# Adaptive-norm network mixing attention, Fourier, pooling, retention, gated recurrence and feed-forward

A Trainium2 kernel in Tile, and a series of changes to it. Each change is traced through the code, then its result is given.

The kernel keeps activations as [128, 512] tiles, those of the context as [128, 256], and multiplies them with weights that are split into a rounded high part and a low remainder, accumulating the products in PSUM. In `first_norm` the modulation rows are formed in `rowp` by `mm0`, copied and transposed to columns by `finish0`, and turned into gains and shifts for two channel tiles per block. Meanwhile the mean squares of `x` and of the context `xc` go through a matmul with `ones` and through `rstd`, and `scaled(k)` and `ctx_norm(k)` produce the normalised pairs that `emit` and `emit_ctx` feed to the first projections. ScalarE does the activations and copies, VectorE and GpSimd the elementwise work, and the SP queue most of the loads. Tracked data dependences and the limited slots of each tag order the engines; the PSUM tags "g", "s" and "m" have 3, 2 and 1 slots.

## The inputs

The reference program's inputs, by name, type and shape:

~~~text
x: float32 [1, 512, 1024]
c: float32 [1, 1024]
ctx: float32 [1, 256, 1024]
c_ctx: float32 [1024]
norm_g: float32 [2, 1024]
w_mod: float32 [2, 1024, 3072]
b_mod: float32 [2, 3072]
w_in: float32 [2, 1024, 3072]
w_fourier: float32 [2, 4, 64, 64]
w_pool: float32 [2, 4, 64, 64]
pool_scale: float32 [2, 256]
qk_norm_g: float32 [2, 2, 64]
lam_vecs: float32 [2, 4, 64]
subln_g: float32 [2, 128]
w_out: float32 [2, 1024, 1024]
c_2: float32 [1, 1024]
w_in_2: float32 [2, 1024, 4096]
w_out_2: float32 [2, 1024, 1024]
ret_norm_w_2: float32 [2, 512]
hgrn_norm_w_2: float32 [2, 512]
hgrn_lb_logits_2: float32 [2, 512]
norm1_w_2: float32 [2, 1024]
norm2_w_2: float32 [2, 1024]
ada_w_2: float32 [2, 1024, 6144]
ada_b_2: float32 [2, 6144]
w_gate_2: float32 [2, 1024, 2816]
w_val_2: float32 [2, 1024, 2816]
conv_w_2: float32 [2, 3, 2816]
conv_b_2: float32 [2, 2816]
w_down_2: float32 [2, 2816, 1024]
final_norm_w_2: float32 [1024]
~~~

## The kernel

This version passes the check below. Parts that the changes do not touch are left out, as marked.

~~~python
import math
from contextlib import ExitStack, contextmanager
from itertools import chain, islice
import numpy as np
import concourse.bass as bass
import concourse.tile as tile
from concourse import mybir
from concourse._compat import with_exitstack
F32 = mybir.dt.float32
F32R = mybir.dt.float32r
BF16 = mybir.dt.bfloat16
U8 = mybir.dt.uint8
AF = mybir.ActivationFunctionType
ALU = mybir.AluOpType
AX = mybir.AxisListType
P = 128
D = 1024
KT = 8
T = 512
C = 256
DFF = 2816
NF = DFF // P
EPS = 1e-6
HEADS = 4
def r32(ap):
    return ap.bitcast(F32)
@with_exitstack
def tile_model(ctx: ExitStack, tc: tile.TileContext, a: dict, out: bass.AP, dbg=None):
    nc = tc.nc
    dbg = dbg or {}
    cp = ctx.enter_context(tc.tile_pool(name="const", bufs=1))
    wp = ctx.enter_context(tc.tile_pool(name="w", bufs=1))
    xp = ctx.enter_context(tc.tile_pool(name="x", bufs=1))
    dp = ctx.enter_context(tc.tile_pool(name="dram", bufs=1, space=bass.MemoryType.DRAM))
    act1 = ExitStack()
    pools = [act1.enter_context(tc.tile_pool(name="act", bufs=1))]
    sub = [None]
    psp = [act1.enter_context(tc.tile_pool(name="ps", bufs=1, space=bass.MemoryType.PSUM))]
    PSB = {"g": 3, "s": 2, "m": 1}
    HOME = {}
    uid = [0]
    TW = {"ta": (T, 3), "tk": (T, 3), "tf": (T + 16, 4), "rs": (16, 12)}
    HOME["rs"] = cp
    for tag in ("y", "hh", "hl", "ta"):
        HOME[tag] = xp
    for tag in ("kl", "kc", "qd", "qc", "qs", "tk", "dt", "e", "of", "sm", "mx", "vl", "vc", "yh", "yl", "ych", "ycl", "xo",
                "y2h", "y2l", "tg"):
        HOME[tag] = sub
    ALL, HA, HB = slice(0, T), slice(0, T // 2), slice(T // 2, T)
    def sb(tag, shape, dt=F32, bufs=1, pool=None):
        uid[0] += 1
        pool = pool or HOME.get(tag) or pools[-1]
        if pool is sub:
            pool = sub[0]
        return pool.tile(shape, dt, name=f"{tag}_{uid[0]}", tag=tag, bufs=bufs)
    def pt(tag, n=512):
        uid[0] += 1
        w = 1024 if tag == "s" else 512
        return psp[0].tile([P, w], F32, name=f"{tag}_{uid[0]}", tag=tag, bufs=PSB[tag])[:, :n]
    def const(name, dt=F32, pool=None, eng=None):
        t = (pool or cp).tile(list(a[name].shape), dt, name=f"c_{name}")
        (eng or nc.gpsimd).dma_start(t, a[name])
        return t
    def tap(name, t):
        if name in dbg:
            nc.gpsimd.dma_start(dbg[name], t)
    act = nc.scalar.activation
    V = nc.vector
    G = nc.gpsimd
    PE = nc.tensor
    nc.scalar.preload_act_table_set("natural_log_exp_and_others")
    PE_, DVE_, ACT_, POOL_ = [g.engine for g in (nc.tensor, nc.vector, nc.scalar, nc.gpsimd)]
    anchor = {}
    def tails(*engs):
        ins = nc.cur_bb.bb.instructions
        return {g: next((i for i in reversed(ins) if i.engine == g), None) for g in engs}
    @contextmanager
    def pinned(*engs, chained=True, behind=None):
# ... lines 79 to 83 left out
        for i in ins[start:]:
            if i.engine in prev:
                if prev[i.engine] is not None:
                    tc.add_manual_dep(i, prev[i.engine].name,
# ... lines 88 to 90 left out
    eps_c = cp.tile([P, 1], F32, name="eps_c")
    V.memset(eps_c, EPS)
    neps_c = cp.tile([P, 1], F32, name="neps_c")
    V.memset(neps_c, -0.5 * EPS)
    one_c = cp.tile([P, 1], F32, name="one_c")
    V.memset(one_c, 1.0)
    ones = cp.tile([P, P], F32, name="ones")
    V.memset(ones, 1.0)
    ident = const("ident")
    class Weights:
        def __init__(self):
            self.src = []
            self.raw = {}
            self.hl = {}
            self.nd = 0
            self.ns = 0
        def add(self, dram, k):
            self.src.append((dram, k))
        def load(self, n):
            while self.nd < min(n, len(self.src)):
                dram, k = self.src[self.nd]
                t = sb("wr", [P, KT, P], F32, 2, wp)
                nc.sync.dma_start(t[:, :k], dram)
                self.raw[self.nd] = t
                self.nd += 1
        def split(self, n):
            while self.ns < min(n, len(self.src)):
                k = self.src[self.ns][1]
                raw = self.raw.pop(self.ns)
                lo = sb("wl", [P, KT, P], F32R, 3, wp)
                hi = sb("wh", [P, KT, P], F32R, 3, wp)
                act(hi[:, :k], raw[:, :k], AF.Copy)
                V.tensor_tensor(out=lo[:, :k], in0=raw[:, :k], in1=r32(hi[:, :k]), op=ALU.subtract)
                self.hl[self.ns] = (hi, lo)
                self.ns += 1
        def get(self, i, ahead=2):
            self.load(i + 2 + ahead)
            self.split(i + 1 + ahead)
            return self.hl.pop(i)
    W = Weights()
    wi = [0]
    def next_w(ahead=2):
        i = wi[0]
        wi[0] += 1
        return W.get(i, ahead)
    def mm3(o, whi, wlo, xhi, xlo, start, stop):
        PE.matmul(o, whi, xhi, start=start, stop=False)
        PE.matmul(o, whi, xlo, start=False, stop=False)
        PE.matmul(o, wlo, xhi, start=False, stop=stop)
    def gemm(o, w, hs, sl=None, k0=0, kn=KT, first=True, last=True, w0=0):
        hi, lo = w
        if sl is not None:
            o = o[:, sl]
        for k in range(kn):
            xh, xl = hs[k0 + k]
            if sl is not None:
                xh, xl = xh[:, sl], xl[:, sl]
            mm3(o, hi[:, w0 + k], lo[:, w0 + k], xh, xl, first and k == 0, last and k == kn - 1)
    def tok_step(tiles, w, j, ks):
        whi, wlo = [t.rearrange("p a b -> p (a b)").rearrange("p (k n) -> p k n", n=2 * P) for t in w]
        for o, hx, b0 in tiles:
            for b in range(2):
                sl = slice((b0 + b) * P, (b0 + b + 1) * P)
                ob = o[:, b * 2 * P:(b + 1) * 2 * P]
                for k in ks:
                    xh, xl = hx[4 * j + k]
                    fst, lst = j == b == k == 0, j == b == 1 and k == 3
                    PE.matmul(ob, xh[:, sl], whi[:, k], start=fst, stop=False, skip_group_check=True)
                    PE.matmul(ob, xh[:, sl], wlo[:, k], start=False, stop=False, skip_group_check=True)
                    PE.matmul(ob, xl[:, sl], whi[:, k], start=False, stop=lst, skip_group_check=True)
    def gemm_tok(tiles, ws=None):
        for j in range(2):
            tok_step(tiles, next_w() if ws is None else ws[j], j, range(4))
    def tmp(tag, n=T):
        return sb(tag, [P, TW[tag][0]], F32, TW[tag][1])[:, :n]
    def rstd(psum, n, scale, tag="ta", r0=None):
        u = tmp(tag, n)
        act(u, psum, AF.Ln, bias=eps_c, scale=scale)
        v = tmp(tag, n)
        act(v, psum, AF.Identity, bias=neps_c, scale=-0.5 * scale)
        r0 = tmp(tag, n) if r0 is None else r0
        act(r0, u, AF.Exp, scale=-0.5)
        act(u, r0, AF.Square)
        V.tensor_tensor(out=v, in0=v, in1=u, op=ALU.mult)
        V.scalar_tensor_tensor(out=r0, in0=v, scalar=1.5, in1=r0, op0=ALU.add, op1=ALU.mult)
        return r0
    def split(dst_hi, dst_lo, src):
        act(dst_hi, src, AF.Copy)
        V.tensor_tensor(out=dst_lo, in0=src, in1=r32(dst_hi), op=ALU.subtract)
    acc = [None, None]
    NT = [("ta", "tf")]
    def stat_add(i, xk, k, sl, eng=None):
        n = sl.stop - sl.start
        if k == 0:
            acc[i] = sb("acc", [P, T], F32, 1, cp) if i == 0 else tmp("tf", C)
            act(acc[i][:, sl], xk[:, sl], AF.Square)
            return None
        s = tmp("ta", n)
        act(s, xk[:, sl], AF.Square)
        if k == KT - 1:
            return s
        (eng or (G if k < KT - 3 else V)).tensor_tensor(out=acc[i][:, sl], in0=acc[i][:, sl], in1=s, op=ALU.add)
    def stats(i, sl, last):
        n = sl.stop - sl.start
        sq = pt("m", n)
        PE.matmul(sq, ones, acc[i][:, sl], start=True, stop=False)
        PE.matmul(sq, ones, last, start=False, stop=True)
        return rstd(sq, n, 1.0 / D, "ta", sb("rn", [P, C], F32, 2, cp))
    def norm_tiles(tag, w):
        return [(sb(tag + "h", [P, w], F32R, KT), sb(tag + "l", [P, w], F32R, KT)) for _ in range(KT)]
    def norm_apply(hs, xs, A, sh, r, sl):
        n = sl.stop - sl.start
        for k in range(KT):
            hh, hl = hs[k]
            t = tmp(NT[0][k % 2], n)
            V.scalar_tensor_tensor(out=t, in0=xs[k][:, sl], scalar=A[:, k:k + 1], in1=r, op0=ALU.mult, op1=ALU.mult)
            act(hh[:, sl], t, AF.Identity, bias=sh[:, k:k + 1])
            V.scalar_tensor_tensor(out=hl[:, sl], in0=t, scalar=sh[:, k:k + 1], in1=r32(hh[:, sl]), op0=ALU.add, op1=ALU.subtract)
    def norm_scaled(hk, xk, A, sh, k):
        hh, hl = hk
        act(hh, xk, AF.Identity, scale=A, bias=sh)
        t = tmp(NT[0][k % 2])
        V.tensor_scalar(out=t, in0=xk, scalar1=A, scalar2=sh, op0=ALU.mult, op1=ALU.add)
        V.tensor_tensor(out=hl, in0=t, in1=r32(hh), op=ALU.subtract)
    def heads(n, hs, mid):
        res = [(next_w(2 - j), pt("g")) for j in range(n)]
        for h, sl in enumerate((HA, HB)):
            mid(h)
            for w, o in res:
                gemm(o, w, hs, sl)
        return res
    def heads_of(parts, mid):
        for h, sl in enumerate((HA, HB)):
            mid(h)
            for f in parts:
                f(sl)
# ... lines 227 to 246 left out
    def bcast_silu(j, i, t=None):
        t = sb("cb", [P, T], F32, 2, cp) if t is None else t
        nc.sync.dma_start(t, a["cvec"][j:j + 1, i * T:(i + 1) * T].to_broadcast([P, T]))
        e = sb("gr", [P, T], F32, 2, wp)
        act(e, t, AF.Exp, scale=-1.0)
        act(e, e, AF.Ln, bias=one_c)
        act(e, e, AF.Exp, scale=-1.0)
        V.tensor_tensor(out=t, in0=t, in1=e, op=ALU.mult)
        return t
    def gemv(wt, m, i, targets):
        t = sb("gr", [P, T], F32, 2, wp)
        nc.sync.dma_start(t, wt[:, i * T:(i + 1) * T])
        for cb, dst in targets:
            s = sb("gs", [P, T], BF16, 1, wp)
            V.scalar_tensor_tensor(out=s, in0=t, scalar=1.0, in1=cb, op0=ALU.mult, op1=ALU.mult,
                                   accum_out=dst[:, i, m:m + 1])
    def mod_finish(mod, b, c0, c1):
        V.tensor_tensor(out=mod[:, 0, c0:c1], in0=mod[:, 0, c0:c1], in1=mod[:, 1, c0:c1], op=ALU.add)
        V.tensor_tensor(out=mod[:, 0, c0:c1], in0=mod[:, 0, c0:c1], in1=b[:, c0:c1], op=ALU.add)
        return mod[:, 0]
    def gain(mod, col, g):
        t = sb("gain", [P, KT], F32, 4, cp)
        V.scalar_tensor_tensor(out=t, in0=mod[:, col:col + KT], scalar=1.0, in1=g, op0=ALU.add, op1=ALU.mult)
        return t
# ... lines 271 to 290 left out
    def make_mod(l):
        mods[l] = (sb("mod", [P, 2, 24], F32, 2, cp), sb("modc", [P, 2, 24], F32, 2, cp))
# ... lines 293 to 296 left out
            def load():
                cbs[:] = [bcast_silu(0, i), bcast_silu(1, i)]
            for j, (l, m) in enumerate([(0, m) for m in range(16, 24)] + [(1, m) for m in range(16)]):
                def go():
                    if j == 0:
                        load()
                    gemv(a["w_mod"][l, m], m, i, [(cbs[0], mods[l][0]), (cbs[1], mods[l][1])])
                yield go
    def gemv_gate1():
        cb = [bcast_silu(0, 0), bcast_silu(0, 1)]
        for m in range(16, 24):
            def go():
                for i in range(2):
                    gemv(a["w_mod"][1, m], m, i, [(cb[i], mods[1][0])])
            yield go
    def gemv_b2(l):
        cb = [bcast_silu(2, 0), bcast_silu(2, 1)]
        for m in range(48):
            def go():
                for i in range(2):
                    gemv(a["ada_w_2"][l, m], m, i, [(cb[i], mods2[l])])
            yield go
    bg = [iter(())]
    def background(n):
        for _ in range(n):
            g = next(bg[0], None)
            if g is None:
                return
            with pinned(chained=False, behind=anchor):
                g()
    sub_stack = [ExitStack()]
    def open_sub(name):
        sub_stack[0].close()
        sub_stack[0] = ExitStack()
        if name:
            sub[0] = sub_stack[0].enter_context(tc.tile_pool(name=name, bufs=1))
    make_mod(0)
    m0 = sb("m0", [P, 2, KT, 2], F32, 1, cp)
    gain0 = sb("gain0", [P, KT, 2], F32, 1, cp)
    x, xc, clast = [], [], [None]
    def load_x(src, k, n=T):
        t = sb("y", [P, T], F32, KT, xp) if n == T else sb("yc", [P, C], F32, KT)
        nc.sync.dma_start(t, src[:, k])
        return t
    def first_norm(hs, hc, emit, emit_ctx):
        open_sub("first")
        ccol = sb("cv", [P, 2, KT], F32, 2, sub[0])
        nc.sync.dma_start(ccol, a["ccol"])
        csig = sb("cv", [P, 2, KT], F32, 2, sub[0])
        act(csig, ccol, AF.Exp, scale=-1.0)
        act(csig, csig, AF.Ln, bias=one_c)
        act(csig, csig, AF.Exp, scale=-1.0)
        c2 = sb("c2", [P, KT, 2], F32, 1, sub[0])
        V.tensor_tensor(out=c2.rearrange("p k c -> p c k"), in0=ccol, in1=csig, op=ALU.mult)
        c4 = sb("c4", [P, KT, 4], F32R, 1, sub[0])
        act(c4[:, :, 0:2], c2, AF.Copy)
        V.tensor_tensor(out=c4[:, :, 2:4], in0=c2, in1=r32(c4[:, :, 0:2]), op=ALU.subtract)
        bias0 = bmod[:, 0, 0:16].rearrange("p (t k) -> p t k", t=2)[:, ::-1]
        raws, rc = {}, [None]
        rowp = pt("s", 1024)
        def load_raw(j, qs):
            for q in qs:
                raws[j, q] = sb("raw", [P, 4, 2 * P], F32, 6, sub[0])
                nc.sync.dma_start(raws[j, q].rearrange("p a b -> p (a b)"), a["w_mod_n"][4 * j + q].rearrange("p a b -> p (a b)"))
        def split0(j, q, eng=None):
            hi = sb("rhi", [P, 4, 2 * P], F32R, 4, sub[0])
            lo = sb("rlo", [P, 4, 2 * P], F32R, 4, sub[0])
            act(hi, raws[j, q], AF.Copy)
            (eng or (V if q else G)).tensor_tensor(out=lo, in0=raws[j, q], in1=r32(hi), op=ALU.subtract)
            raws[j, q] = hi, lo
        def mm0(j, q):
            h = q % 2
            o = rowp[0:4, j % 2 * T + q // 2 * 2 * P:j % 2 * T + (q // 2 + 1) * 2 * P]
            for k in range(4):
                fst, lst = h == k == 0, h == 1 and k == 3
                if isinstance(raws[j, q], tuple):
                    hi, lo = raws[j, q]
                    PE.matmul(o, c4[:, 4 * h + k], hi[:, k], start=fst, stop=False)
                    PE.matmul(o, c4[:, 4 * h + k], lo[:, k], start=False, stop=lst)
                else:
                    PE.matmul(o, r32(c4[:, 4 * h + k]), raws[j, q][:, k], start=fst, stop=lst)
        def finish0(j):
            n = 4
            rows = sb("rows", [P, T], F32, 2, sub[0])
            act(rows[0:n], rowp[0:n, j % 2 * T:(j % 2 + 1) * T], AF.Copy)
            cols = pt("m", 4 * n)
            for q in range(4):
                PE.transpose(cols[:, q * n:(q + 1) * n], rows[0:n, q * P:(q + 1) * P], ident[0:n, 0:n])
            c3 = cols.rearrange("p (t m c) -> p t m c", t=2, m=2)
            ks = slice(2 * j, 2 * j + 2)
            dst = m0[:, :, ks]
            bv = bias0[:, :, ks].rearrange("p t (m o) -> p t m o", o=1).to_broadcast([P, 2, 2, 2])
            V.tensor_tensor(out=dst, in0=c3[:, :, :, 0:2], in1=bv, op=ALU.add)
            V.tensor_tensor(out=dst, in0=c3[:, :, :, 2:4], in1=dst, op=ALU.add)
            V.scalar_tensor_tensor(out=gain0[:, ks], in0=m0[:, 0, ks], scalar=1.0,
                                   in1=ng1[:, 0, ks].rearrange("p (m o) -> p m o", o=1).to_broadcast([P, 2, 2]), op0=ALU.add, op1=ALU.mult)
        def scaled(k):
            norm_scaled(hs[k], x[k], gain0[:, k, 0:1], m0[:, 1, k, 0:1], k)
        def scaled(k):
            norm_scaled(hs[k], x[k], gain0[:, k, 0:1], m0[:, 1, k, 0:1], k)
        def square_sum(xs, n):
            sq = pt("m", n)
            for k in range(KT):
                s = tmp("ta", n)
                act(s, xs[k], AF.Square)
                PE.matmul(sq, ones, s, start=(k == 0), stop=(k == KT - 1))
            return sq
        def scaled(k):
            norm_scaled(hs[k], x[k], gain0[:, k, 0:1], m0[:, 1, k, 0:1], k)
        def ctx_norm(k):
            hh, hl = hc[k]
            t = tmp("tf", C)
            G.tensor_tensor(out=t, in0=xc[k], in1=rc[0], op=ALU.mult)
            act(hh, t, AF.Identity, scale=gain0[:, k, 1:2], bias=m0[:, 1, k, 1:2])
            act(t, t, AF.Identity, scale=gain0[:, k, 1:2], bias=m0[:, 1, k, 1:2])
            G.tensor_tensor(out=hl, in0=t, in1=r32(hh), op=ALU.subtract)
        def apply_r(k, eng):
            eng.tensor_tensor(out=x[k], in0=x[k], in1=r, op=ALU.mult)
        def ctx_sum(k):
            s = sb("cs", [P, C], F32, 2, sub[0])
            G.tensor_tensor(out=s if k else acc_c, in0=xc[k], in1=xc[k], op=ALU.mult)
            if k:
                G.tensor_tensor(out=acc_c, in0=acc_c, in1=s, op=ALU.add)
        x.extend(load_x(a["xT"], k) for k in range(KT))
        load_raw(0, range(4))
        W.load(1)
        xc.extend(load_x(a["cT"], k, C) for k in range(KT))
        W.load(2)
        load_raw(1, range(4))
        for k in range(KT):
            last = stat_add(0, x[k], k, ALL, V)
        acc_c = tmp("tf", C)
        for k in range(KT):
            ctx_sum(k)
        sq = pt("m")
        PE.matmul(sq, ones, acc[0], start=True, stop=False)
        PE.matmul(sq, ones, last, start=False, stop=True)
        split0(0, 2, V)
        for q in range(4):
            mm0(0, q)
        r = sb("rx", [P, T], F32, 1, sub[0])
        for sl in (HA, HB):
            rstd(sq[:, sl], C, 1.0 / D, "ta", r[:, sl])
        apply_r(0, V)
        apply_r(1, V)
        finish0(0)
        W.split(1)
        scaled(0)
        split0(1, 0)
        W.split(2)
        scaled(1)
        split0(1, 1)
        load_raw(2, (0, 1))
        W.load(3)
        emit(0)
        split0(1, 2)
        emit(1)
        mm0(1, 0)
        mm0(1, 1)
        split0(1, 3)
        load_raw(2, (2, 3))
        load_raw(3, (0, 1))
        mm0(1, 2)
        mm0(1, 3)
        split0(2, 0)
        apply_r(2, V)
        apply_r(3, V)
        finish0(1)
        sqc = pt("m", C)
        PE.matmul(sqc, ones, acc_c, start=True, stop=True)
        split0(2, 1)
        mm0(2, 0)
        scaled(2)
        scaled(3)
        mm0(2, 1)
        rc[0] = rstd(sqc, C, 1.0 / D, "ta", sb("rn", [P, C], F32, 2, cp))
        split0(2, 2)
        emit(2)
        split0(2, 3)
        ctx_norm(0)
        ctx_norm(1)
        mm0(2, 2)
        apply_r(4, V)
        W.load(4)
        W.split(3)
        load_raw(3, (2, 3))
        emit(3)
        mm0(2, 3)
        split0(3, 0)
        apply_r(5, V)
        emit_ctx(0)
        finish0(2)
        split0(3, 1)
        scaled(4)
        scaled(5)
        emit_ctx(1)
        mm0(3, 0)
        mm0(3, 1)
        split0(3, 2)
        apply_r(6, V)
        emit(4)
        split0(3, 3)
        apply_r(7, V)
        mm0(3, 2)
        ctx_norm(2)
        ctx_norm(3)
        mm0(3, 3)
        emit(5)
        finish0(3)
        emit_ctx(2)
        scaled(6)
        ctx_norm(4)
        scaled(7)
        ctx_norm(5)
        emit_ctx(3)
        emit(6)
        ctx_norm(6)
        ctx_norm(7)
        emit(7)
        for k in range(4, KT):
            emit_ctx(k)
        open_sub("att0")
    xnorm = [None, None]
    x_dram = dp.tile([P, KT, T], F32, name="x_dram")
    cst = {}
    def load_consts():
        cst["qkg"] = const("qk_g", pool=pools[0], eng=nc.sync)
        qkg = cst["qkg"]
        V.tensor_scalar(out=qkg[:, :, 0:1], in0=qkg[:, :, 0:1], scalar1=0.125, scalar2=None, op0=ALU.mult)
        cst["subg"] = const("subln", pool=pools[0], eng=nc.sync)
        cst["pscale"] = const("pool_scale", pool=pools[0], eng=nc.sync)
        cst["invw"] = const("inv_w", pool=pools[0], eng=nc.sync)
        cst["inve"] = const("inv_edge", pool=pools[0], eng=nc.sync)
        cst["inve_c"] = const("inv_edge_c", pool=pools[0], eng=nc.sync)
        subg = cst["subg"]
        lamt = tmp("ta")
        nc.gpsimd.dma_start(lamt, a["lam_vecs"].to_broadcast([P, 512]))
        lamv = lamt.rearrange("p (a b c) -> p a b c", a=2, b=4)
        lam2 = cp.tile([P, 2, 2], F32, name="lam2")
        lams = tmp("ta", 64)
        nlam = cst["nlam"] = cp.tile([P, 2], F32, name="nlam")
        for l in range(2):
# ... lines 539 to 542 left out
        for l in range(2):
            li = 0.8 - 0.6 * math.exp(-0.3 * l)
            V.tensor_tensor(out=nlam[:, l:l + 1], in0=lam2[:, l, 1:2], in1=lam2[:, l, 0:1], op=ALU.subtract)
            V.tensor_scalar(out=nlam[:, l:l + 1], in0=nlam[:, l:l + 1], scalar1=-li, scalar2=None, op0=ALU.add)
            V.tensor_scalar(out=subg[:, l:l + 1], in0=subg[:, l:l + 1], scalar1=1.0 - li, scalar2=None, op0=ALU.mult)
# ... lines 548 to 561 left out
    def qk_sums(ss, o, i):
        s = tmp("tk")
        act(s, o, AF.Square)
        V.tensor_reduce(out=ss[:, 8 * i:8 * i + 8], in_=s.rearrange("p (a d) -> p a d", d=64), op=ALU.add, axis=AX.X)
    def qk_scale(x, o, r, i):
        V.tensor_tensor(out=x.rearrange("p (a d) -> p a d", d=64), in0=o.rearrange("p (a d) -> p a d", d=64),
                        in1=r[:, 8 * i:8 * i + 8].rearrange("p (a o) -> p a o", o=1).to_broadcast([P, 8, 64]), op=ALU.mult)
# ... lines 569 to 587 left out
    def qk_ctx(o, scaled):
        ss = tmp("rs", 8)
        qk_sums(ss, o, 0)
        r = rstd(ss, 8, 1.0 / 64, "rs")
        x = sb("qs", [P, T], F32, 4)
        if scaled:
            qk_scale(x, o, r, 0)
        else:
            act(x, o, AF.Copy)
        return [x], r
    def k_prep(xr, n, gcol):
# ... lines 599 to 605 left out
        for i in range(2):
# ... lines 607 to 610 left out
            for k, a0, b0 in ((k0, 0, 64), (k1, 64, 0)):
                A, B = slice(a0, a0 + 64), slice(b0, b0 + 64)
                if gcol is None:
                    act(k[A], q3[A], AF.Copy)
                    V.tensor_tensor(out=k[B], in0=q3[A], in1=r32(k[A]), op=ALU.subtract)
                else:
                    act(k[A], q3[A], AF.Identity, scale=gcol[A])
                    V.scalar_tensor_tensor(out=k[B], in0=q3[A], scalar=gcol[A], in1=r32(k[A]), op0=ALU.mult, op1=ALU.subtract)
            res.append((k0, k1))
        return res
    def q_prep(xr, n, i, gcol):
# ... lines 622 to 636 left out
        if gcol is None:
            act(h, tr, AF.Copy)
            V.tensor_tensor(out=lw, in0=tr, in1=r32(h), op=ALU.subtract)
        else:
            act(h, tr, AF.Identity, scale=gcol)
            V.scalar_tensor_tensor(out=lw, in0=tr, scalar=gcol, in1=r32(h), op0=ALU.mult, op1=ALU.subtract)
        return [(h[:, m * n:(m + 1) * n], lw[:, m * n:(m + 1) * n]) for m in range(2)]
    def attend(l, qd, n, klat, kctx, vlat, vctx, ytile):
        nk = (T if klat is not None else 0) + C
        of = ytile
        for hf in range(n // 256):
            dt = sb("dt", [P, 6, 256], F32, 2)
            for qq in range(2):
# ... lines 650 to 652 left out
                for m in range(2):
# ... lines 654 to 664 left out
                    e = sb("e", [P, 768], F32, 3)[:, :nk]
                    act(e, sc, AF.Exp, bias=mx, accum_out=sm[:, m:m + 1])
                    es.append(e)
                V.reciprocal(sm[:, 2:4], sm[:, 0:2])
# ... lines 669 to 672 left out
                for g0 in range(0, nkt, 4):
# ... lines 674 to 678 left out
                    act(dt[:, g0:g0 + gn, qq * P:(qq + 1) * P], tr3, AF.Copy)
            vs = (vlat or []) + vctx
            o = pt("m", 256)
            for qq in range(2):
# ... lines 683 to 685 left out
            act(of[:, hf * 256:(hf + 1) * 256], o, AF.Copy)
        s = tmp("ta", n)
        act(s, of, AF.Square)
        nb = n // P
# ... lines 690 to 695 left out
        for b in range(nb):
            PE.transpose(tr[:, b * P:(b + 1) * P], s[:, b * P:(b + 1) * P], ident)
        act(ytile, tr, AF.Identity, scale=cst["subg"][:, l:l + 1])
    def fourier_w(l, c, cs):
        w2 = tmp("ta", 64)
        nc.gpsimd.dma_start(w2, a["w_fourier"][l, c])
        cw = tmp("ta", 2 * P)
        V.memset(cw, 0.0)
        pw = pt("m", 128)
        PE.matmul(pw[:, 0:64], cs[:, 0:P], w2, start=True, stop=True)
        PE.matmul(pw[:, 64:128], cs[:, P:2 * P], w2, start=True, stop=True)
        for g in range(2):
            rows = slice(64 * g, 64 * g + 64)
# ... lines 709 to 721 left out
    def fourier(ats, c, n, cw, tables, ytile):
        N = 258 if n == T else 256
        gt = tmp("tf", 2 * N)
        ct, st = tables
        for i in range(2):
# ... lines 727 to 732 left out
        if n == T:
# ... lines 734 to 738 left out
            PE.matmul(o2, cw[:, P:2 * P], gt[:, N:2 * N], start=True, stop=True)
            V.tensor_tensor(out=ytile[:, 0:257], in0=o1s[:, 0:257], in1=o2[:, 0:257], op=ALU.subtract)
            V.tensor_tensor(out=ytile[:, 257:512][:, ::-1], in0=o1s[:, 1:256], in1=o2[:, 1:256], op=ALU.add)
        else:
# ... lines 743 to 746 left out
    def pool_w(l, c):
        w = tmp("ta", P)
        V.memset(w, 0.0)
        for g in range(2):
            nc.gpsimd.dma_start(w[64 * g:64 * g + 64, 64 * g:64 * g + 64], a["w_pool"][l, 2 * c + g])
        return w
    def pool(psum, n, l, c, w, ytile):
        PAD = 8
        u = tmp("tf", n + 2 * PAD)
        V.memset(u[:, 0:PAD], 0.0)
        V.memset(u[:, PAD + n:], 0.0)
        act(u[:, PAD:PAD + n], psum, AF.Copy)
        s = tmp("tf", n + 2 * PAD)
        q = tmp("tf", n + 2 * PAD)
        N = n + 2 * PAD
        V.tensor_tensor(out=s[:, 1:N], in0=u[:, 0:N - 1], in1=u[:, 1:N], op=ALU.add)
# ... lines 763 to 773 left out
        ed = cst["inve"] if n == T else cst["inve_c"]
        t = tmp("tf", n)
        V.scalar_tensor_tensor(out=t[:, 8:n - 8], in0=m[:, 8:n - 8], scalar=cst["invw"][:, c:c + 1], in1=u[:, PAD + 8:PAD + n - 8],
                               op0=ALU.mult, op1=ALU.subtract)
        V.tensor_tensor(out=m[:, 0:8], in0=m[:, 0:8], in1=ed[:, c, 0:8], op=ALU.mult)
        V.tensor_tensor(out=m[:, n - 8:n], in0=m[:, n - 8:n], in1=ed[:, c, 8:16], op=ALU.mult)
        V.tensor_tensor(out=t[:, 0:8], in0=m[:, 0:8], in1=u[:, PAD:PAD + 8], op=ALU.subtract)
        V.tensor_tensor(out=t[:, n - 8:n], in0=m[:, n - 8:n], in1=u[:, PAD + n - 8:PAD + n], op=ALU.subtract)
        o = pt("m", n)
        PE.matmul(o, w, t, start=True, stop=True)
        act(ytile, o, AF.Identity, scale=cst["pscale"][:, l, c:c + 1])
    def gate_mul(psum, n, ytile):
        e = tmp("tf", n)
        act(e, psum, AF.Exp, scale=-1.0)
        V.tensor_tensor(out=ytile, in0=psum, in1=ytile, op=ALU.mult)
        act(e, e, AF.Ln, bias=one_c)
        act(e, e, AF.Exp, scale=-1.0)
        V.tensor_tensor(out=ytile, in0=ytile, in1=e, op=ALU.mult)
    def resid(psum, xt, gcol, new):
        V.scalar_tensor_tensor(out=new, in0=psum, scalar=gcol, in1=xt, op0=ALU.mult, op1=ALU.add)
    def mixer(l):
# ... lines 795 to 804 left out
            def emit(k):
                if k == 0:
                    wk.append(next_w(0))
                    wp0.append(next_w(0))
                if k == 4:
                    wk.append(next_w(0))
                tok_step([(ok[i], hs, 2 * i) for i in range(2)], wk[k // 4], k // 4, (k % 4,))
                gemm(op0, wp0[0], hs, None, k, 1, k == 0, k == KT - 1, k)
            def emit_ctx(k):
                tok_step([(okc, hc, 0)], wk[k // 4], k // 4, (k % 4,))
                gemm(opc, wp0[0], hc, None, k, 1, k == 0, k == KT - 1, k)
# ... lines 816 to 821 left out
        else:
# ... lines 823 to 828 left out
            def mid(h):
                if h == 0:
                    norm_apply(hs, x, Ax, mx, xnorm[0][0], HA)
                    xnorm[1] = stats(0, HB, xnorm[0][1])
                else:
                    norm_apply(hs, x, Ax, mx, xnorm[1], HB)
                    norm_apply(hc, xc, Ac, mc, stats(1, HA, clast[0]), HA)
            def k_part(sl):
                if not wk:
                    wk.append(next_w(2))
                    wp0.append(next_w(1))
                    wk.append(next_w(0))
                i = 0 if sl is HA else 1
                gemm_tok([(ok[i], hs, 2 * i)], wk)
            def p_part(sl):
                gemm(op0, wp0[0], hs, sl)
# ... lines 845 to 847 left out
        def tok(n_ctx=True):
            os_ = [pt("g"), pt("g")]
            oc = pt("g") if n_ctx else None
            gemm_tok([(os_[0], hs, 0), (os_[1], hs, 2)] + ([(oc, hc, 0)] if n_ctx else []))
            return os_, oc
        def four():
            tabs_x = dft_tables(T)
            cs = sb("e", [P, 768], F32, 3)[:, :2 * P]
            nc.gpsimd.dma_start(cs, a["cs64"])
            os_, oc = tok(do_ctx)
            ats = []
            for o in os_:
                ats.append(tmp("tf"))
                act(ats[-1], o, AF.Copy)
            if do_ctx:
                atc = sb("e", [P, 768], F32, 3)[:, :T]
                act(atc, oc, AF.Copy)
            cws = [fourier_w(l, c, cs) for c in range(2)]
            for c in range(2):
                fourier(ats, c, T, cws[c], tabs_x, y[c])
# ... lines 868 to 887 left out
        def gates(m):
            w = next_w()
            o = pt("g")
            gemm(o, w, hs)
            gate_mul(o, T, y[m])
            if do_ctx:
                oc = pt("g", C)
                gemm(oc, w, hc)
                gate_mul(oc, C, yc[m])
# ... lines 897 to 922 left out
        def att(h, t):
            kl, kc, qx, qcx, v, vc = t
            i = h % 2
            hv = slice(i * P, (i + 1) * P)
            vs = [[z[:, j, hv] for j in range(z.shape[1])] for z in (v, vc)]
            attend(l, q_prep(qx, T, i, None), T, kl[i], kc[i], vs[0], vs[1], y[4 + h])
            if do_ctx:
                attend(l, q_prep(qcx, C, i, gq), C, None, kc[i], None, vs[1], yc[4 + h])
# ... lines 931 to 967 left out
        def load(m, ahead):
            xos[m] = sb("xo", [P, T], F32, 3)
            nc.sync.dma_start(xos[m], (a["xT"] if l == 0 else x_dram)[:, m])
            x[m] = sb("y", [P, T], F32, KT, xp)
            return next_w(ahead)
        def res(m, o, sl):
            resid(o[:, sl], xos[m][:, sl], mx[:, 16 + m:17 + m], x[m][:, sl])
            s = stat_add(0, x[m], m, sl)
            if sl.stop == T:
                if l == 0:
                    nc.sync.dma_start(x_dram[:, m], x[m])
                tap(f"x{l}_{m}", x[m])
            return s
        def full(m, w):
            oc = pt("g", C)
            gemm(oc, w, ycs)
            xo = sb("xo", [P, T], F32, 3)[:, :C]
            nc.sync.dma_start(xo, a["cT"][:, m])
            xc[m] = sb("yc", [P, C], F32, KT)
            resid(oc, xo, mc[:, 16 + m:17 + m], xc[m])
            clast[0] = stat_add(1, xc[m], m, HA)
        xnorm[0] = out_phase(2, load, lambda o, w, sl: gemm(o, w, ys, sl), res, full if do_ctx else None)
    mods2 = {}
    def make_mod2(l):
        mods2[l] = sb("mod2", [P, 2, 48], F32, 2, cp)
        b2 = sb("b2", [P, 48], F32, 2, cp)
        nc.gpsimd.dma_start(b2, a["ada_b_2"][l])
        return b2
    def const2(name, dt=F32, pool=None):
        t = sb("k_" + name, list(a[name].shape), dt, 1, pool or cp)
        nc.gpsimd.dma_start(t, a[name])
        return t
# ... lines 1000 to 1005 left out
    with pinned(DVE_, ACT_, chained=False):
        lbm = sb("lbm", [P, HEADS], F32, 1, cp)
        V.tensor_tensor(out=lbm, in0=lbl[:, 0], in1=lbl[:, 1], op=ALU.max)
        for j in range(2):
            V.tensor_tensor(out=lbl[:, j], in0=lbl[:, j], in1=lbm, op=ALU.subtract)
        act(lbl, lbl, AF.Exp)
        V.tensor_tensor(out=lbm, in0=lbl[:, 0], in1=lbl[:, 1], op=ALU.add)
# ... lines 1013 to 1021 left out
    psp[0] = ctx.enter_context(tc.tile_pool(name="ps2", bufs=1, space=bass.MemoryType.PSUM))
    pools.append(ctx.enter_context(tc.tile_pool(name="act2", bufs=1)))
    tabs = {}
    def load_tables():
        for n in ("rot_cos", "rot_sin", "decay", "seg"):
            tabs[n] = const2(n, F32, sub[0])
        lm = sb("up", [P, 768], F32, 1, sub[0])[:, :384]
        nc.gpsimd.dma_start(lm, a["lmask"])
        tabs["lmask"] = sb("k_lmask", [P, 6, 256], U8, 1, sub[0])
        for i in range(6):
            V.tensor_copy(tabs["lmask"][:, i].rearrange("p (b s) -> p b s", b=4),
                          lm[:, i * 64:(i + 1) * 64].rearrange("p (o s) -> p o s", o=1).to_broadcast([P, 4, 64]))
    TW["t"] = (T, 5)
    NT[0] = ("ta", "t")
    def t_(n=T):
        return tmp("t", n)
    def u_():
        return sb("u", [P, T], F32, 9, sub[0])
    def v_pair():
        os_ = [pt("g"), pt("g")]
        gemm_tok([(os_[0], hs2[0], 0), (os_[1], hs2[0], 2)])
        v = sb("v", [P, 4, 2 * P], F32, 2, sub[0])
        for i in range(2):
            act(v[:, 2 * i:2 * i + 2].rearrange("p a b -> p (a b)"), os_[i], AF.Copy)
        return v
    hs2 = [None]
    def head_norm(o, wcol, ytile):
# ... lines 1049 to 1057 left out
        for j in range(4):
            PE.transpose(tr[:, j * P:(j + 1) * P], of[:, j * P:(j + 1) * P], ident)
        act(ytile, tr, AF.Identity, scale=wcol)
    def rotary(psum, scale):
        xs = u_()
        act(xs, psum, AF.Identity, scale=scale)
        t2 = u_()
        V.tensor_tensor(out=t2[0:64], in0=xs[64:128], in1=tabs["rot_sin"][64:128], op=ALU.mult)
        V.tensor_tensor(out=t2[64:128], in0=xs[0:64], in1=tabs["rot_sin"][0:64], op=ALU.mult)
        V.tensor_tensor(out=xs, in0=xs, in1=tabs["rot_cos"], op=ALU.mult)
        V.tensor_tensor(out=xs, in0=xs, in1=t2, op=ALU.add)
        return xs
    def retention(h, q, k, v, ytile):
        sd = sb("sd", [P, 1280], F32, 1, sub[0])
        offs = [0, 512, 896, 1152]
        for j in range(4):
# ... lines 1074 to 1084 left out
    def hgrn_prep(l, h, zp):
        e = u_()
        act(e, zp, AF.Exp, scale=-1.0)
        ln2 = u_()
        act(ln2, e, AF.Ln, bias=one_c)
        k = u_()
        V.tensor_tensor(out=k, in0=zp, in1=ln2, op=ALU.add)
        act(k, k, AF.Exp, scale=-1.0)
        if l == 1:
            act(e, e, AF.Ln, bias=one_c, scale=lbl[:, 1, h:h + 1])
            V.tensor_tensor(out=ln2, in0=ln2, in1=e, op=ALU.subtract)
            V.tensor_scalar(out=k, in0=k, scalar1=lbl[:, 0, h:h + 1], scalar2=None, op0=ALU.mult)
        c = u_()
        V.tensor_tensor_scan(out=c, data0=tabs["seg"], data1=ln2, initial=0.0, op0=ALU.mult, op1=ALU.add)
        return k, c
    def silu_ps(psum, tag=None):
        e = u_() if tag is None else sb(tag, [P, T], F32, 3)
        act(e, psum, AF.Exp, scale=-1.0)
        act(e, e, AF.Ln, bias=one_c)
        act(e, e, AF.Exp, scale=-1.0)
        V.tensor_tensor(out=e, in0=psum, in1=e, op=ALU.mult)
        return e
    def hgrn(l, h, k, c, q, v, ytile):
        tot = c.rearrange("p (n s) -> p n s", s=64)[:, :, 63:64]
        ref = sb("ref", [P, 3, 8], F32, 2, sub[0])
        V.memset(ref, 0.0)
        r4 = [ref[:, j].rearrange("p (n o) -> p n o", o=1) for j in range(3)]
        def view(j, step, off, cnt):
            return ref[:, j].rearrange("p (n s) -> p n s", s=step)[:, :, off:off + 1]
        def tv(step, off):
            return tot.rearrange("p (n s) o -> p n (s o)", s=step)[:, :, off:off + 1]
# ... lines 1116 to 1123 left out
        for j in (6, 7):
            V.tensor_tensor(out=view(2, 8, j, 1), in0=view(2, 8, j - 1, 1), in1=tv(8, j - 1), op=ALU.subtract)
        def level(hh):
            d = u_()
            if hh < 64:
                c3 = c.rearrange("p (n s) -> p n s", s=2 * hh)
                d3 = d.rearrange("p (n s) -> p n s", s=2 * hh)
                rr = c3[:, :, hh - 1:hh].to_broadcast([P, T // (2 * hh), 2 * hh])
            else:
                c3 = c.rearrange("p (n s) -> p n s", s=64)
                d3 = d.rearrange("p (n s) -> p n s", s=64)
                rr = r4[{64: 0, 128: 1, 256: 2}[hh]].to_broadcast([P, 8, 64])
            V.tensor_tensor(out=d3, in0=c3, in1=rr, op=ALU.subtract)
            d4 = d.rearrange("p (n t s) -> p n t s", t=2, s=hh)
# ... lines 1138 to 1197 left out
        def mid(h):
            norm_apply(hs, x, A1, sh, (xnorm[0][0], xnorm[1])[h], (HA, HB)[h])
            if h == 0:
                xnorm[1] = stats(0, HB, xnorm[0][1])
# ... lines 1202 to 1254 left out
        def res(m, o, sl):
            resid(o[:, sl], x[m][:, sl], mod[:, 16 + m:17 + m], x[m][:, sl])
            if sl.stop == T:
                tap(f"m{l}_{m}", x[m])
            return stat_add(0, x[m], m, sl)
        xnorm[0] = out_phase(2, lambda m, ah: next_w(ah), lambda o, w, sl: gemm(o, w, ys, sl), res)
        open_sub(None)
    def ffn_layer(l):
# ... lines 1263 to 1267 left out
        def mid(h):
            norm_apply(hs, x, A2, mod[:, 24:32], (xnorm[0][0], xnorm[1])[h], (HA, HB)[h])
            if h == 0:
                xnorm[1] = stats(0, HB, xnorm[0][1])
# ... lines 1272 to 1301 left out
        tc.add_manual_dep(ld.ins, last_silu.ins.name,
                          mybir.DependencyInfo(mybir.DependencyClass.NoSync, mybir.DependencyReason.DATA), reason="act set")
        ks = [(k0, min(KT, NF - k0)) for k0 in range(0, NF, KT)]
        def load(m, ahead):
            if m < KT - 1:
                return None
            return [next_w(2 - j) for j in range(len(ks))]
        def mm(o, ws, sl):
            for j, (k0, kn) in enumerate(ks):
                gemm(o, next_w() if ws is None else ws[j], gs, sl, k0, kn, k0 == 0, k0 + kn == NF)
        def res(m, o, sl):
            resid(o[:, sl], x[m][:, sl], mod[:, 40 + m:41 + m], x[m][:, sl])
            if sl.stop == T:
                tap(f"f{l}_{m}", x[m])
            return stat_add(0, x[m], m, sl)
        xnorm[0] = out_phase(1, load, mm, res)
    fpool = [None]
    for l in range(2):
        with tc.tile_pool(name=f"mix{l}", bufs=1) as fpool[0]:
            ssm_layer(l)
        with tc.tile_pool(name=f"ffn{l}", bufs=1) as fpool[0]:
# ... lines 1323 to 1329 left out
def _f(x):
    return np.ascontiguousarray(x, dtype=np.float32)
def _cols(v):
    return _f(np.asarray(v).reshape(-1, P).T)
def _wtiles(w):
    k, n = w.shape
    return np.asarray(w).reshape(k // P, P, n // P, P).transpose(2, 1, 0, 3)
def _mixed(w, order):
    w = np.asarray(w).reshape(KT, P, -1, P)
    r = []
    for t in order:
        if isinstance(t, tuple):
            b = w[:, :, list(t[:2])].reshape(2, 4, P, 2 * P).transpose(0, 2, 1, 3)
            r += [b[j].reshape(P, KT, P) for j in (t[2:] or (0, 1))]
        else:
            r.append(w[:, :, t].transpose(1, 0, 2))
    return np.stack(r)
def _layout(i):
# ... lines 1348 to 1360 left out
    r["qk_g"] = _f(np.tile(g["qk_norm_g"], (1, 1, 2)).transpose(2, 0, 1))
# ... lines 1362 to 1390 left out
    r["seg"] = _f(np.tile((np.arange(T) % 64 != 0).astype(np.float32), (P, 1)))
    r["ident"] = np.eye(P, dtype=np.float32)
    row = np.repeat(np.arange(T // 64), 64).astype(np.float32)
    col = np.tile(np.arange(64), T // 64).astype(np.float32)
# ... lines 1395 to 1430 left out
def kernel(**inputs):
# ... lines 1432 to 1435 left out
    aps = {n: nc.dram_tensor(n, v.shape, mybir.dt.from_np(v.dtype), kind="ExternalInput").ap()
           for n, v in arrays.items()}
    o = nc.dram_tensor("out_0_dram", (KT, P, T), F32, kind="ExternalOutput").ap()
# ... lines 1439 to 1444 left out
~~~

## The check

Each version is built for the chip and then run in the instruction-level simulator with its race detector on. The run must end, and the outputs must be finite and agree with the reference within bounds. A version can fail by a data race (a PSUM bank conflict among them), a semaphore race, a deadlock, NaN or inf, wrong values, a read of memory that it has not written, or a refusal by the build. The simulator fills memory that was never written with NaN and refuses most reads of bytes that still belong to an earlier tile. Tile gives a tile its slot at its first write; tiles of one tag take their slots in the order in which the code first writes them, while other ready work may be reordered; a deadlock over slots is found when the kernel is built.

## Change 1, to the kernel above

~~~diff
--- before.py
+++ after.py
@@ -405,13 +405,18 @@
             norm_scaled(hs[k], x[k], gain0[:, k, 0:1], m0[:, 1, k, 0:1], k)
         def ctx_norm(k):
             hh, hl = hc[k]
-            t = tmp("tf", C)
-            G.tensor_tensor(out=t, in0=xc[k], in1=rc[0], op=ALU.mult)
-            act(hh, t, AF.Identity, scale=gain0[:, k, 1:2], bias=m0[:, 1, k, 1:2])
-            act(t, t, AF.Identity, scale=gain0[:, k, 1:2], bias=m0[:, 1, k, 1:2])
-            G.tensor_tensor(out=hl, in0=t, in1=r32(hh), op=ALU.subtract)
+            for o in (hh, xc[k]):
+                act(o, xc[k], AF.Identity, scale=gain0[:, k, 1:2], bias=m0[:, 1, k, 1:2])
+            G.tensor_tensor(out=hl, in0=xc[k], in1=r32(hh), op=ALU.subtract)
+        def apply_rc(k):
+            G.tensor_tensor(out=xc[k], in0=xc[k], in1=rc[0], op=ALU.mult)
         def apply_r(k, eng):
             eng.tensor_tensor(out=x[k], in0=x[k], in1=r, op=ALU.mult)
+        def ctx_sum(k):
+            s = sb("cs", [P, C], F32, 2, sub[0])
+            G.tensor_tensor(out=s if k else acc_c, in0=xc[k], in1=xc[k], op=ALU.mult)
+            if k:
+                G.tensor_tensor(out=acc_c, in0=acc_c, in1=s, op=ALU.add)
         def ctx_sum(k):
             s = sb("cs", [P, C], F32, 2, sub[0])
             G.tensor_tensor(out=s if k else acc_c, in0=xc[k], in1=xc[k], op=ALU.mult)
@@ -431,9 +436,8 @@
         sq = pt("m")
         PE.matmul(sq, ones, acc[0], start=True, stop=False)
         PE.matmul(sq, ones, last, start=False, stop=True)
-        split0(0, 2, V)
-        for q in range(4):
-            mm0(0, q)
+        mm0(0, 2)
+        mm0(0, 3)
         r = sb("rx", [P, T], F32, 1, sub[0])
         for sl in (HA, HB):
             rstd(sq[:, sl], C, 1.0 / D, "ta", r[:, sl])
@@ -470,6 +474,8 @@
         scaled(3)
         mm0(2, 1)
         rc[0] = rstd(sqc, C, 1.0 / D, "ta", sb("rn", [P, C], F32, 2, cp))
+        apply_rc(0)
+        apply_rc(1)
         split0(2, 2)
         emit(2)
         split0(2, 3)
@@ -483,6 +489,12 @@
         emit(3)
         mm0(2, 3)
         split0(3, 0)
+        apply_rc(2)
+        apply_rc(3)
+        apply_rc(4)
+        apply_rc(5)
+        apply_rc(6)
+        apply_rc(7)
         apply_r(5, V)
         emit_ctx(0)
         finish0(2)
~~~

The change makes ctx_norm work in place on xc[k], moves the multiplication by rc[0] into a new apply_rc called for every k, repeats ctx_sum's definition, and replaces split0(0, 2, V) and the four mm0(0, q) calls with mm0(0, 2) and mm0(0, 3). Two things are to be checked: whether each xc[k] is multiplied by rc[0] before ctx_norm(k), and whether all of rowp that finish0(0) reads has been written.

`rc[0]` comes from `rstd(sqc, ...)`, and `sqc` is the matmul over `acc_c`, the sum that all eight `ctx_sum(k)` build from unscaled tiles. `apply_rc(0)` and `apply_rc(1)` follow that line, and `ctx_norm(0)` stands later, after `split0(2, 3)`. `apply_rc(2)` to `apply_rc(7)` follow `split0(3, 0)`, while `ctx_norm(2)` stands after `mm0(3, 2)`. Each `xc[k]` is multiplied once and in time.

`mm0(0, q)` writes 256 columns of `rowp[0:4]` starting at `q // 2 * 2 * P`: q = 0 and 1 fill 0 to 255, q = 2 and 3 fill 256 to 511. Only q = 2 and 3 are called now. The `mm0(1, q)` calls write columns 512 to 1023, and `mm0(2, 0)`, the next writer of column 0, stands after `finish0(0)`.

`finish0(0)` starts with `act(rows[0:n], rowp[0:n, ...], AF.Copy)` over columns 0 to 511, with n = 4. Columns 0 to 255 of that fresh PSUM tile have no writer, so the copy reads unwritten memory.

Verdict: it reads memory that it has not written, or goes out of bounds.

Result: the version read memory that it had not written, or went out of bounds.

~~~text
RuntimeError: Attempt to read data for psum tensor s_45_142 (id: 5) accessed memory that's partially uninitialized
~~~

## Change 2, to the kernel above

~~~diff
--- before.py
+++ after.py
@@ -358,25 +358,25 @@
             for q in qs:
                 raws[j, q] = sb("raw", [P, 4, 2 * P], F32, 6, sub[0])
                 nc.sync.dma_start(raws[j, q].rearrange("p a b -> p (a b)"), a["w_mod_n"][4 * j + q].rearrange("p a b -> p (a b)"))
-        def split0(j, q, eng=None):
+        def split0(j, q):
             hi = sb("rhi", [P, 4, 2 * P], F32R, 4, sub[0])
             lo = sb("rlo", [P, 4, 2 * P], F32R, 4, sub[0])
             act(hi, raws[j, q], AF.Copy)
-            (eng or (V if q else G)).tensor_tensor(out=lo, in0=raws[j, q], in1=r32(hi), op=ALU.subtract)
+            (V if q else G).tensor_tensor(out=lo, in0=raws[j, q], in1=r32(hi), op=ALU.subtract)
             raws[j, q] = hi, lo
         def mm0(j, q):
-            h = q % 2
-            o = rowp[0:4, j % 2 * T + q // 2 * 2 * P:j % 2 * T + (q // 2 + 1) * 2 * P]
+            n, h = 4 if j else 2, q % 2
+            o = rowp[0:n, j % 2 * T + q // 2 * 2 * P:j % 2 * T + (q // 2 + 1) * 2 * P]
             for k in range(4):
                 fst, lst = h == k == 0, h == 1 and k == 3
-                if isinstance(raws[j, q], tuple):
+                if j:
                     hi, lo = raws[j, q]
                     PE.matmul(o, c4[:, 4 * h + k], hi[:, k], start=fst, stop=False)
                     PE.matmul(o, c4[:, 4 * h + k], lo[:, k], start=False, stop=lst)
                 else:
-                    PE.matmul(o, r32(c4[:, 4 * h + k]), raws[j, q][:, k], start=fst, stop=lst)
+                    PE.matmul(o, c2[:, 4 * h + k], raws[j, q][:, k], start=fst, stop=lst)
         def finish0(j):
-            n = 4
+            n = 2 if j == 0 else 4
             rows = sb("rows", [P, T], F32, 2, sub[0])
             act(rows[0:n], rowp[0:n, j % 2 * T:(j % 2 + 1) * T], AF.Copy)
             cols = pt("m", 4 * n)
@@ -387,7 +387,8 @@
             dst = m0[:, :, ks]
             bv = bias0[:, :, ks].rearrange("p t (m o) -> p t m o", o=1).to_broadcast([P, 2, 2, 2])
             V.tensor_tensor(out=dst, in0=c3[:, :, :, 0:2], in1=bv, op=ALU.add)
-            V.tensor_tensor(out=dst, in0=c3[:, :, :, 2:4], in1=dst, op=ALU.add)
+            if j:
+                V.tensor_tensor(out=dst, in0=c3[:, :, :, 2:4], in1=dst, op=ALU.add)
             V.scalar_tensor_tensor(out=gain0[:, ks], in0=m0[:, 0, ks], scalar=1.0,
                                    in1=ng1[:, 0, ks].rearrange("p (m o) -> p m o", o=1).to_broadcast([P, 2, 2]), op0=ALU.add, op1=ALU.mult)
         def scaled(k):
@@ -405,24 +406,27 @@
             norm_scaled(hs[k], x[k], gain0[:, k, 0:1], m0[:, 1, k, 0:1], k)
         def ctx_norm(k):
             hh, hl = hc[k]
-            t = tmp("tf", C)
-            G.tensor_tensor(out=t, in0=xc[k], in1=rc[0], op=ALU.mult)
-            act(hh, t, AF.Identity, scale=gain0[:, k, 1:2], bias=m0[:, 1, k, 1:2])
-            act(t, t, AF.Identity, scale=gain0[:, k, 1:2], bias=m0[:, 1, k, 1:2])
-            G.tensor_tensor(out=hl, in0=t, in1=r32(hh), op=ALU.subtract)
+            for o in (hh, xc[k]):
+                act(o, xc[k], AF.Identity, scale=gain0[:, k, 1:2], bias=m0[:, 1, k, 1:2])
+            G.tensor_tensor(out=hl, in0=xc[k], in1=r32(hh), op=ALU.subtract)
+        def apply_rc(k):
+            G.tensor_tensor(out=xc[k], in0=xc[k], in1=rc[0], op=ALU.mult)
         def apply_r(k, eng):
             eng.tensor_tensor(out=x[k], in0=x[k], in1=r, op=ALU.mult)
         def ctx_sum(k):
-            s = sb("cs", [P, C], F32, 2, sub[0])
+            s = tmp("ta", C)
             G.tensor_tensor(out=s if k else acc_c, in0=xc[k], in1=xc[k], op=ALU.mult)
             if k:
                 G.tensor_tensor(out=acc_c, in0=acc_c, in1=s, op=ALU.add)
+        load_raw(0, (0, 1))
         x.extend(load_x(a["xT"], k) for k in range(KT))
-        load_raw(0, range(4))
+        load_raw(0, (2, 3))
         W.load(1)
         xc.extend(load_x(a["cT"], k, C) for k in range(KT))
         W.load(2)
         load_raw(1, range(4))
+        mm0(0, 0)
+        mm0(0, 1)
         for k in range(KT):
             last = stat_add(0, x[k], k, ALL, V)
         acc_c = tmp("tf", C)
@@ -431,9 +435,8 @@
         sq = pt("m")
         PE.matmul(sq, ones, acc[0], start=True, stop=False)
         PE.matmul(sq, ones, last, start=False, stop=True)
-        split0(0, 2, V)
-        for q in range(4):
-            mm0(0, q)
+        mm0(0, 2)
+        mm0(0, 3)
         r = sb("rx", [P, T], F32, 1, sub[0])
         for sl in (HA, HB):
             rstd(sq[:, sl], C, 1.0 / D, "ta", r[:, sl])
@@ -461,9 +464,9 @@
         split0(2, 0)
         apply_r(2, V)
         apply_r(3, V)
-        finish0(1)
         sqc = pt("m", C)
         PE.matmul(sqc, ones, acc_c, start=True, stop=True)
+        finish0(1)
         split0(2, 1)
         mm0(2, 0)
         scaled(2)
~~~

The change runs block 0 unsplit from c2, issues part of it earlier, makes ctx_norm work in place beside a new apply_rc, gives ctx_sum's s tag "ta", and moves sqc's matmul ahead of finish0(1). Two things are to be checked: whether the single "m" slot can pass from sqc to the cols of finish0(1), and whether each xc[k] carries the factor rc[0] when ctx_norm(k) reads it.

`PSB` gives tag "m" one slot, and `sqc` is now written before the `cols` of `finish0(1)`. So the first `PE.transpose` into `cols` needs `sqc` released. The readers of `sqc` are the two `act` calls in `rstd(sqc, C, 1.0 / D, "ta", ...)` that write `u` and `v`, tiles of tag "ta".

Before them in the code stands `scaled(2)`, whose `t` in `norm_scaled` is also "ta", since k is even. Tiles of one tag are first written in code order, so `u` must follow `t`, even with a "ta" slot free. `t` is written from `gain0[:, 2, 0:1]`, which `finish0(1)` computes out of `cols`. Hence `cols` waits for `sqc`, `sqc` for `u`, `u` for `t`, and `t` for `cols`: the circle is closed.

A second fault lies in the context. `ctx_norm` no longer multiplies by `rc[0]`, and `apply_rc` is never called, so no `xc[k]` carries the factor. That alters values only when the kernel runs; the slot circle is met first, at the build.

Verdict: it deadlocks.

Result: the version deadlocked.

~~~text
DeadlockException: Deadlock detected!
Tile m_122_406 (needed by I-407, InstMatmult from kernel.py::384) is waiting for a slot of tag 'm' of pool 'ps' (bufs=1); all of that tag's slots are held by m_120_402.
Tile raw_138_497 (needed by I-498, InstDMACopy from kernel.py::360) is waiting for a slot of tag 'raw' of pool 'first' (bufs=6); all of that tag's slots are held by raw_108_314, raw_114_372, raw_115_374, raw_116_376, raw_117_378, raw_137_495.
Tile wr_209_906 (needed by I-907, InstDMACopy from kernel.py::113) is waiting for a slot of tag 'wr' of pool 'w' (bufs=2); all of that tag's slots are held by wr_109_316, wr_134_489.
Tile cb_719_3435 (needed by I-3436, InstDMACopy from kernel.py::249) is waiting for a slot of tag 'cb' of pool 'const' (bufs=2); all of that tag's slots are held by cb_302_1582, cb_304_1589.
[cut]
~~~

## Change 3, to the kernel above

~~~diff
--- before.py
+++ after.py
@@ -405,13 +405,18 @@
             norm_scaled(hs[k], x[k], gain0[:, k, 0:1], m0[:, 1, k, 0:1], k)
         def ctx_norm(k):
             hh, hl = hc[k]
-            t = tmp("tf", C)
-            G.tensor_tensor(out=t, in0=xc[k], in1=rc[0], op=ALU.mult)
-            act(hh, t, AF.Identity, scale=gain0[:, k, 1:2], bias=m0[:, 1, k, 1:2])
-            act(t, t, AF.Identity, scale=gain0[:, k, 1:2], bias=m0[:, 1, k, 1:2])
-            G.tensor_tensor(out=hl, in0=t, in1=r32(hh), op=ALU.subtract)
+            for o in (hh, xc[k]):
+                act(o, xc[k], AF.Identity, scale=gain0[:, k, 1:2], bias=m0[:, 1, k, 1:2])
+            G.tensor_tensor(out=hl, in0=xc[k], in1=r32(hh), op=ALU.subtract)
+        def apply_rc(k):
+            G.tensor_tensor(out=xc[k], in0=xc[k], in1=rc[0], op=ALU.mult)
         def apply_r(k, eng):
             eng.tensor_tensor(out=x[k], in0=x[k], in1=r, op=ALU.mult)
+        def ctx_sum(k):
+            s = sb("cs", [P, C], F32, 2, sub[0])
+            G.tensor_tensor(out=s if k else acc_c, in0=xc[k], in1=xc[k], op=ALU.mult)
+            if k:
+                G.tensor_tensor(out=acc_c, in0=acc_c, in1=s, op=ALU.add)
         def ctx_sum(k):
             s = sb("cs", [P, C], F32, 2, sub[0])
             G.tensor_tensor(out=s if k else acc_c, in0=xc[k], in1=xc[k], op=ALU.mult)
@@ -470,6 +475,8 @@
         scaled(3)
         mm0(2, 1)
         rc[0] = rstd(sqc, C, 1.0 / D, "ta", sb("rn", [P, C], F32, 2, cp))
+        apply_rc(0)
+        apply_rc(1)
         split0(2, 2)
         emit(2)
         split0(2, 3)
@@ -483,6 +490,12 @@
         emit(3)
         mm0(2, 3)
         split0(3, 0)
+        apply_rc(2)
+        apply_rc(3)
+        apply_rc(4)
+        apply_rc(5)
+        apply_rc(6)
+        apply_rc(7)
         apply_r(5, V)
         emit_ctx(0)
         finish0(2)
~~~

The change makes ctx_norm work in place on xc[k], moves the multiplication by rc[0] into a new apply_rc called in two groups, and repeats the definition of ctx_sum. Two things are to be checked: whether each xc[k] is multiplied by rc[0] exactly once between ctx_sum(k) and ctx_norm(k), and whether the activation into hh reads xc[k] before the in-place one overwrites it.

`ctx_sum(k)` squares the loaded `xc[k]` for all eight k into `acc_c`. `sqc` is the matmul over `acc_c`, and `rc[0]` is `rstd` of `sqc`, so any `apply_rc`, which reads `rc[0]`, depends on all eight sums. The first group, k = 0 and 1, follows the `rc[0]` line, and `ctx_norm(0)` and `ctx_norm(1)` come after `split0(2, 3)`. The second group, k = 2 to 7, follows `split0(3, 0)`, and `ctx_norm(2)`, the earliest of that group, comes after `mm0(3, 2)`. Two plus six calls cover each k once. The second `ctx_sum` has the body of the first.

In `ctx_norm` the tuple `(hh, xc[k])` puts the activation into `hh` first. The second overwrites what the first reads, so a tracked dependence keeps that order; both use the same scale and bias. `hl` then subtracts `hh` from the full-precision result in `xc[k]`, the arithmetic formerly done in `t`. The later residual in `full` loads the context again from `a["cT"]`, so it does not need the overwritten tile.

Verdict: it passes the check.

Result: the version passed the check.

## Change 4, on top of change 3

~~~diff
--- before.py
+++ after.py
@@ -417,17 +417,15 @@
             G.tensor_tensor(out=s if k else acc_c, in0=xc[k], in1=xc[k], op=ALU.mult)
             if k:
                 G.tensor_tensor(out=acc_c, in0=acc_c, in1=s, op=ALU.add)
-        def ctx_sum(k):
-            s = sb("cs", [P, C], F32, 2, sub[0])
-            G.tensor_tensor(out=s if k else acc_c, in0=xc[k], in1=xc[k], op=ALU.mult)
-            if k:
-                G.tensor_tensor(out=acc_c, in0=acc_c, in1=s, op=ALU.add)
+        load_raw(0, (0, 1))
         x.extend(load_x(a["xT"], k) for k in range(KT))
-        load_raw(0, range(4))
+        load_raw(0, (2, 3))
         W.load(1)
         xc.extend(load_x(a["cT"], k, C) for k in range(KT))
         W.load(2)
         load_raw(1, range(4))
+        mm0(0, 0)
+        mm0(0, 1)
         for k in range(KT):
             last = stat_add(0, x[k], k, ALL, V)
         acc_c = tmp("tf", C)
~~~

The change drops the repeated ctx_sum definition, loads raws[0, 0] and raws[0, 1] ahead of x, and adds mm0(0, 0) and mm0(0, 1) before the stat_add loop, keeping the later loop over mm0(0, q). Two things are to be checked: whether rowp[0:4, 0:256] holds each product once when finish0(0) reads it, and whether the six "raw" slots suffice until the later mm0 calls.

`mm0(0, 0)` and `mm0(0, 1)` run twice over `rowp[0:4, 0:256]`, both times from unsplit `raws`, since only `raws[0, 2]` is split. The early pair closes its group with `stop` at h = 1, k = 3. In the later loop, `mm0(0, 0)` has `start=fst` true at k = 0. The Trainium skill's page "PSUM — Partial Sum Buffer" says that such a first matmul clears the written bits and overwrites its output, so the early sums are replaced, and the following seven matmuls accumulate. `finish0(0)` stands after the loop and reads each product once.

Tag "raw" has six slots. The four tiles of block 0 and `raws[1, 0]`, `raws[1, 1]` take them, and `raws[1, 2]` and `raws[1, 3]` wait. `raws[0, 2]` is freed by `split0(0, 2, V)`, and the other three of block 0 by the later `mm0` loop. Those lines need `c4`, `rowp`, block 0 and the first of the four slots each of "rhi" and "rlo", none of which waits for `raws[1, 2]` or `raws[1, 3]`. `raws[1, 2]` is first read in `split0(1, 2)`, behind them, so no circle forms. One `ctx_sum` definition remains.

Verdict: it passes the check.

Result: the version passed the check.
